# A change to a kernel

A Trainium2 kernel in Tile. Each change is traced through the code before it is run; then its result is given, and at the end why.

## The inputs

From the reference program:

~~~python
D_MODEL = 2048
BATCH = 1
SEQ = 512
DEPTH = 1
HEAD_DIM = 128
N_HEADS = D_MODEL // HEAD_DIM
N_FOX_HEADS = N_HEADS // 2
N_NSA_HEADS = N_HEADS - N_FOX_HEADS
NSA_GROUP = 4
NSA_KV_HEADS = N_NSA_HEADS // NSA_GROUP
D_MIX = (N_FOX_HEADS + N_NSA_HEADS) * HEAD_DIM
CMP_BLOCK = 32
CMP_STRIDE = 16
SLC_BLOCK = 64
SLC_TOPK = 16
WINDOW = 512
Q_BLOCK = 128
D_FF = -(-8 * D_MODEL // (3 * 256)) * 256
RMS_EPS = 1e-6
NEG_INF = -1e30
FORCE_SCORE = 1e9
FOX_W = N_FOX_HEADS * HEAD_DIM
NSA_W = N_NSA_HEADS * HEAD_DIM
KV_W = NSA_KV_HEADS * HEAD_DIM
IN_SPLITS = (FOX_W, FOX_W, FOX_W, N_FOX_HEADS, NSA_W, KV_W, KV_W, KV_W, KV_W, KV_W, KV_W, 3 * N_NSA_HEADS)
IN_WIDTH = sum(IN_SPLITS)
kernel_name = "hybrid_fox_nsa_parallel_heads"
_drawn_inputs = setup_inputs
def setup_inputs(seed: int = 0) -> dict:
    key = jax.random.key(seed)
    ks = jax.random.split(key, 20)
    f32 = jnp.float32
    nrm = lambda k, shape, s: jax.random.normal(k, shape, f32) * s
    gain = lambda k, shape: 1.0 + 0.02 * jax.random.normal(k, shape, f32)
    L = DEPTH
    return {
        "x": nrm(ks[0], (BATCH, SEQ, D_MODEL), 1.0),
        "attn_norm": gain(ks[1], (L, D_MODEL)),
        "w_in": nrm(ks[2], (L, D_MODEL, IN_WIDTH), D_MODEL ** -0.5),
        "fox_forget_bias": 3.0 + 0.5 * jax.random.normal(ks[3], (L, N_FOX_HEADS), f32),
        "fox_q_norm": gain(ks[4], (L, HEAD_DIM)),
        "fox_k_norm": gain(ks[5], (L, HEAD_DIM)),
        "nsa_q_norm": gain(ks[6], (L, HEAD_DIM)),
        "cmp_k_norm": gain(ks[7], (L, HEAD_DIM)),
        "slc_k_norm": gain(ks[8], (L, HEAD_DIM)),
        "win_k_norm": gain(ks[9], (L, HEAD_DIM)),
        "cmp_pos_k": nrm(ks[10], (L, CMP_BLOCK, HEAD_DIM), 0.02),
        "cmp_pos_v": nrm(ks[11], (L, CMP_BLOCK, HEAD_DIM), 0.02),
        "cmp_w_k": nrm(ks[12], (L, CMP_BLOCK, HEAD_DIM, HEAD_DIM), (CMP_BLOCK * HEAD_DIM) ** -0.5),
        "cmp_w_v": nrm(ks[13], (L, CMP_BLOCK, HEAD_DIM, HEAD_DIM), (CMP_BLOCK * HEAD_DIM) ** -0.5),
        "w_out": nrm(ks[14], (L, D_MIX, D_MODEL), D_MIX ** -0.5),
        "ffn_norm": gain(ks[15], (L, D_MODEL)),
        "w_gate": nrm(ks[16], (L, D_MODEL, D_FF), D_MODEL ** -0.5),
        "w_up": nrm(ks[17], (L, D_MODEL, D_FF), D_MODEL ** -0.5),
        "w_down": nrm(ks[18], (L, D_FF, D_MODEL), D_FF ** -0.5),
    }
def setup_inputs(seed=0):
    import zlib
    import numpy as np
    out = dict(_drawn_inputs(seed))
    spreads = {}
    factors = {'attn_norm': 4.775,
     'fox_q_norm': 8.0,
     'fox_k_norm': 8.0,
     'nsa_q_norm': 8.0,
     'cmp_k_norm': 8.0,
     'slc_k_norm': 8.0,
     'win_k_norm': 8.0,
     'cmp_pos_k': 31.684,
     'cmp_pos_v': 25.34,
     'ffn_norm': 3.953}
    for name, (base, spread) in spreads.items():
        noise = np.random.default_rng([zlib.crc32(name.encode()), seed]).standard_normal(out[name].shape)
        drawn = base * np.exp(spread * noise) if base else spread * noise
        out[name] = __import__('jax').numpy.asarray(drawn.astype(out[name].dtype))
    for name, factor in factors.items():
        out[name] = (out[name] * factor).astype(out[name].dtype)
    return out
~~~

## The kernel

This version passes the check below.

~~~python
from contextlib import ExitStack
import concourse.bass as bass
import concourse.tile as tile
from concourse import mybir
from concourse._compat import with_exitstack
from concourse.masks import make_identity
F32 = mybir.dt.float32
FR = mybir.dt.float32r
AF = mybir.ActivationFunctionType
OP = mybir.AluOpType
AX = mybir.AxisListType
PSUM = bass.MemoryType.PSUM
P = 128
D = 2048
T = 512
NK = D // P
HD = 128
NH = 8
NB = T // P
DFF = 5632
NF = DFF // P
NJ = NF // 2
NG = 4
HALF = 8
SCALE = HD ** -0.5
EPS = 1e-6
BIG = 1e30
FAR = 1e33
V_FQ, V_FK, V_NQ, V_CK, V_SK, V_WK = range(6)
V_AN = 6
V_FN = V_AN + NK
V_PK = V_FN + NK
V_PV = V_PK + 32
V_N = V_PV + 32
POFF = (0, 128, 384, 768)
TOFF = (0, 512, 1024, 896)
PROD = ((1, 2, 0, 0), (6, 1, 1, 0), (0, 0, 2, 0), (5, 5, 0, 1), (3, 4, 1, 1), (4, 3, 2, 1), (2, 6, 3, 0))
FORM = 2 * 7 * 256
@with_exitstack
def hybrid_layer(ctx: ExitStack, tc: tile.TileContext, xT, vec, ffb, wfg, wfirst, win, cmpw, wout, wgu, wdn, out):
    nc = tc.nc
    pers = ctx.enter_context(tc.tile_pool(name="pers", bufs=1))
    att = ctx.enter_context(ExitStack())
    wst_ = ctx.enter_context(ExitStack())
    wpl = wst_.enter_context(tc.tile_pool(name="wpl", bufs=1, side="right"))
    oxp = att.enter_context(tc.tile_pool(name="oxp", bufs=1))
    ap_ = att.enter_context(tc.tile_pool(name="att", bufs=1))
    ps = ctx.enter_context(tc.tile_pool(name="ps", bufs=1, space=PSUM))
    nc.scalar.preload_act_table_set("natural_log_exp_and_others")
    bigm = pers.tile([P, 16 * 2 * T], FR, name="bigm")
    def big(i):
        return bigm[:, i * 2 * T:(i + 1) * 2 * T].rearrange("p (s t) -> p s t", s=2)
    def ftile(name):
        return pers.tile([P, T], F32, tag="f", name=name, bufs=4)
    def split(dst, src, scale=None, neg=None):
        if scale is None:
            nc.scalar.activation(dst[:, 0], src, AF.Copy)
            nc.vector.tensor_tensor(dst[:, 1], src, dst[:, 0].bitcast(F32), op=OP.subtract)
        else:
            nc.scalar.activation(dst[:, 0], src, AF.Copy, scale=scale)
            nc.vector.scalar_tensor_tensor(dst[:, 1], src, scale, dst[:, 0].bitcast(F32),
                                           op0=OP.mult, op1=OP.subtract)
    def load_w(src, name):
        n = src.shape[-1]
        st = wpl.tile([P, HALF * P], F32, tag="ws", name=f"ws_{name}", bufs=3)
        nc.sync.dma_start(st[:, :n], src)
        wp = wpl.tile([P, 2, HALF * P], FR, tag="wp", name=f"wp_{name}", bufs=2)
        split(wp[:, :, :n], st[:, :n])
        return wp
    def mm3(o, lh, ll, rh, rl, start, stop):
        nc.tensor.matmul(o, lh, rh, start=start, stop=False)
        nc.tensor.matmul(o, lh, rl, start=False, stop=False)
        nc.tensor.matmul(o, ll, rh, start=False, stop=stop)
    def run(steps):
        for _ in steps:
            pass
    def weave(main, side, n, m, d=0, r=0):
        done = 0
        for i, _ in enumerate(main):
            while done * (n - d) < (i + 1 - d) * (m - r) and next(side, side) is not side:
                done += 1
        run(side)
    def gemm_steps(o, srcs, mov, name):
        k = 0
        for j, src in enumerate(srcs):
            wp = load_w(src, f"{name}_{j}")
            for kk in range(src.shape[-1] // P):
                s = slice(kk * P, (kk + 1) * P)
                mm3(o, wp[:, 0, s], wp[:, 1, s], mov[k][:, 0, :], mov[k][:, 1, :],
                    k == 0, k == len(mov) - 1)
                k += 1
                yield
        assert k == len(mov)
    def gemm(*args):
        run(gemm_steps(*args))
    vt = pers.tile([P, V_N], F32, name="vt")
    nc.scalar.dma_start(vt, vec)
    def v1(i):
        return vt[:, i:i + 1]
    ident = pers.tile([P, P], F32, name="ident")
    make_identity(nc, ident)
    onesf = ftile("onesf")[:, :P]
    nc.vector.memset(onesf, 1.0)
    ones = pers.tile([P, P], FR, name="ones")
    nc.vector.tensor_copy(ones, onesf)
    identr = ap_.tile([P, NH], FR, name="identr")
    nc.vector.tensor_copy(identr, ident[:, :NH])
    def rsqrt(dst, src, n, tmp):
        nc.scalar.activation(dst, src, AF.Ln, scale=1.0 / n, bias=EPS)
        nc.scalar.activation(dst, dst, AF.Exp, scale=-0.5)
        nc.scalar.activation(tmp, dst, AF.Square)
        nc.vector.scalar_tensor_tensor(tmp, src, n * EPS, tmp, op0=OP.add, op1=OP.mult)
        nc.vector.tensor_scalar(tmp, tmp, -0.5 / n, 1.5, op0=OP.mult, op1=OP.add)
        nc.vector.tensor_tensor(dst, dst, tmp, op=OP.mult)
    def colsum(o, src, fr):
        split(fr, src)
        nc.tensor.matmul(o, ones, fr[:, 0], start=True, stop=False)
        nc.tensor.matmul(o, ones, fr[:, 1], start=False, stop=True)
    xg = []
    acc = pers.tile([P, T], F32, name="acc")
    rstd = pers.tile([P, T], F32, name="rstd")
    def row_rstd(name):
        fr = big(15) if name == "r2" else ap_.tile([P, 2, T], FR, tag="fr", name=f"fr_{name}")
        o = ps.tile([P, T], F32, tag="m", name=f"ps_{name}")
        colsum(o, acc, fr)
        rsqrt(rstd, o, float(D), ftile(f"tmp_{name}"))
    E = ap_.tile([P, T], F32, tag="ck", name="E")
    nc.gpsimd.iota(E, pattern=[[-1, T]], base=384, channel_multiplier=1, allow_small_or_imprecise_dtypes=True)
    nc.gpsimd.affine_select(E, E, pattern=[[-1, T]], compare_op=OP.is_ge, fill=FAR, base=384, channel_multiplier=1)
    dc = ap_.tile([P, NB, 32], F32, name="dc")
    nc.gpsimd.iota(dc, pattern=[[P, NB], [-16, 32]], base=-31, channel_multiplier=1, allow_small_or_imprecise_dtypes=True)
    mc = ap_.tile([P, NB, 32], F32, name="mc")
    nc.vector.tensor_scalar(mc, dc, 0.0, None, op0=OP.is_ge)
    nc.gpsimd.affine_select(dc, dc, pattern=[[P, NB], [-16, 32]], compare_op=OP.is_ge, fill=FAR, base=-31, channel_multiplier=1)
    pc = []
    for g in range(2):
        t = ap_.tile([P, NB, 64], F32, name=f"pc{g}")
        nc.vector.memset(t, 0.0)
        pc.append(t)
    gneg = ap_.tile([P, 2], F32, name="gneg")
    nc.vector.tensor_scalar_mul(gneg[:, 0:1], v1(V_FQ), -SCALE)
    nc.vector.tensor_scalar_mul(gneg[:, 1:2], v1(V_NQ), -SCALE)
    nproj = [0]
    def scaled(z, name, early=False):
        t = oxp.tile([P, T], F32, tag="ox", name=f"t_{name}", bufs=16) if early else ftile(f"t_{name}")
        nc.vector.tensor_tensor(t, z, rstd, op=OP.mult)
        return t
    def proj(name):
        z = ps.tile([P, T], F32, tag="g", name=f"ps_{name}", bufs=2)
        i = nproj[0]
        nproj[0] += 1
        yield from gemm_steps(z, [win[i, 0], win[i, 1]], xg, name)
        return scaled(z, name)
    live = {}
    def normed(name, gain, tag, bufs):
        t = yield from proj(name)
        sq = ftile(f"sq_{name}")
        nc.scalar.activation(sq, t, AF.Square)
        yield
        fr = ap_.tile([P, 2, T], FR, tag="fr", name=f"fr_{name}")
        o = ps.tile([P, T], F32, tag="m", name=f"ss_{name}")
        colsum(o, sq, fr)
        yield
        y = ftile(f"y_{name}")
        rsqrt(y, o, float(HD), ftile(f"tmp_{name}"))
        nc.vector.scalar_tensor_tensor(t, t, gain, y, op0=OP.mult, op1=OP.mult)
        r = ap_.tile([P, 2, T], FR, tag=tag, name=name, bufs=bufs)
        split(r, t)
        live[name] = r
    def value(name):
        t = yield from proj(name)
        yield
        o = ps.tile([P, T], F32, tag="t", name=f"vT_{name}", bufs=2)
        for i in range(NB):
            nc.tensor.transpose(o[:, i * P:(i + 1) * P], t[:, i * P:(i + 1) * P], ident)
        r = ap_.tile([P, 2, T], FR, tag="kv", name=name, bufs=5)
        split(r, o)
        live[name] = r
    class Branch:
        def __init__(self, name, q, k, v, nbs, gcol):
            self.name, self.q, self.k, self.v, self.nbs, self.gcol = name, q, k, v, nbs, gcol
        def scores(self):
            name, q, k = self.name, self.q, self.k
            self.p = p = ap_.tile([P, 1280], F32, tag="p", name=f"p_{name}", bufs=2)
            st = ap_.tile([P, 3, NB], F32, tag="st", name=f"st_{name}", bufs=4)
            for i in reversed(range(NB)):
                n = P * (i + 1)
                s = ps.tile([P, T], F32, tag="s", name=f"s_{name}{i}", bufs=2)
                qs = slice(i * P, n)
                mm3(s[:, :n], q[:, 0, qs], q[:, 1, qs], k[:, 0, :n], k[:, 1, :n], True, True)
                pi = p[:, POFF[i]:POFF[i] + n]
                nc.vector.tensor_tensor_reduce(pi, s[:, :n], self.nbs(i), 1.0, 3e38, OP.add, OP.min, st[:, 0, i:i + 1])
                nc.scalar.activation(pi, pi, AF.Exp, scale=-1.0, bias=st[:, 0, i:i + 1], accum_out=st[:, 1, i:i + 1])
                yield
            nc.vector.tensor_scalar_max(st[:, 2], st[:, 1], 1e-30)
            nc.vector.reciprocal(st[:, 2], st[:, 2])
            if self.gcol is not None:
                nc.vector.tensor_tensor(st[:, 2], st[:, 2], gate[:, :, self.gcol], op=OP.mult)
            for i in reversed(range(NB)):
                pi = p[:, POFF[i]:POFF[i] + P * (i + 1)]
                nc.vector.tensor_scalar_mul(pi, pi, st[:, 2, i:i + 1])
        def transposes(self):
            name, p = self.name, self.p
            self.pt = pt = ap_.tile([P, 2, 1280], FR, tag="pt", name=f"pt_{name}")
            for js in ((0,), (1, 3), (2,)):
                b = ps.tile([P, T], F32, tag="t", name=f"pT_{name}{js[0]}", bufs=2)
                o0 = TOFF[js[0]]
                w = 0
                for j in js:
                    for i in range(j, NB):
                        c = TOFF[j] - o0 + (i - j) * P
                        nc.tensor.transpose(b[:, c:c + P], p[:, POFF[i] + j * P:POFF[i] + (j + 1) * P], ident)
                        w += P
                split(pt[:, :, o0:o0 + w], b[:, :w])
                yield
        def pv(self, o, start, stop):
            v, pt = self.v, self.pt
            for n, j in enumerate((0, 1, 3, 2)):
                c = slice(TOFF[j], TOFF[j] + T - j * P)
                vs = slice(j * P, (j + 1) * P)
                mm3(o[:, j * P:], v[:, 0, vs], v[:, 1, vs], pt[:, 0, c], pt[:, 1, c],
                    start and n == 0, stop and n == NB - 1)
                yield
    oT = {}
    def keep(h, o):
        oT[h] = oxp.tile([P, T], F32, tag="ox", name=f"o{h}", bufs=16)
        nc.scalar.activation(oT[h], o, AF.Copy)
    def windows(which, pos):
        for half in range(2):
            if half == 0:
                xb = [ap_.tile([P, 2, T], FR, tag="q", name=f"xb_{which}{hl}", bufs=2) for hl in range(2)]
                xb = [b.rearrange("p g t -> p (g t)") for b in xb]
            else:
                xb = ap_.tile([P, 2, 1280], FR, tag="pt", name=f"xb_{which}")
                xb = [xb[:, hl, :2 * T] for hl in range(2)]
            for g in range(2):
                c = slice(g * T, (g + 1) * T)
                tmp = ftile(f"xt_{which}{half}{g}")
                pv = vt[:, None, pos + 16 * half:pos + 16 * half + 16].to_broadcast([P, 32, 16])
                nc.vector.tensor_tensor(tmp.rearrange("p (n l) -> p n l", l=16),
                                        tokens[which][g].rearrange("p (n l) -> p n l", l=16), pv, op=OP.add)
                nc.scalar.activation(xb[0][:, c], tmp, AF.Copy)
                nc.vector.tensor_tensor(xb[1][:, c], tmp, xb[0][:, c].bitcast(F32), op=OP.subtract)
                yield
            live[which, half] = xb
    def compress(which):
        z = ps.tile([P, 2, P], F32, tag="m", name=f"z_{which}")
        wi = 0 if which == "kc" else 4
        for b in range(8):
            st = oxp.tile([P, T], F32, tag="ox", name=f"ws_{which}{b}", bufs=16)
            nc.sync.dma_start(st, cmpw[wi + b // 2, :, b % 2 * T:(b % 2 + 1) * T])
            wp = ap_.tile([P, 2, T], FR, tag="kv", name=f"wp_{which}{b}", bufs=5)
            split(wp, st)
            for jj in range(4):
                l = 4 * b + jj
                xh, xl = live[which, l // 16]
                m = 64 if l < 16 else 63
                ws = slice(jj * P, (jj + 1) * P)
                at = bass.ds(l, m, step=16)
                nc.tensor.matmul(z[:m], xh[:, at], wp[:, :, ws], start=(l == 0), stop=False)
                nc.tensor.matmul(z[:m, 0], xl[:, at], wp[:, 0, ws], start=False, stop=(l == 31))
                yield
        r = ftile(f"zs_{which}")[:64, :P]
        nc.scalar.activation(r, z[:64, 0], AF.Copy)
        nc.vector.tensor_tensor(r, r, z[:64, 1], op=OP.add)
        if which == "kc":
            zks = ftile("zks")[:64, :P]
            ss = ap_.tile([64, 4], F32, name="ss")
            nc.scalar.activation(zks, r, AF.Square, accum_out=ss[:, 0:1])
            rsqrt(ss[:, 1:2], ss[:, 0:1], float(HD), ss[:, 2:3])
            nc.vector.tensor_scalar_mul(zks, r, ss[:, 1:2])
            yield
            zkT = ps.tile([P, 64], F32, tag="t", name="zkT", bufs=2)
            nc.tensor.transpose(zkT, zks, ident[:64, :64])
            split(Kc, zkT, v1(V_CK))
        else:
            split(Vc, r)
    def compressed(h, q, o):
        g = h // 4
        slope = 2.0 ** -(h + 1)
        s = ps.tile([P, NB, 64], F32, tag="m", name=f"sc{h}")
        gs = slice(32 * g, 32 * g + 32)
        for i in range(NB):
            qs = slice(i * P, (i + 1) * P)
            nc.tensor.matmul(s[:, i, :], q[:, 0, qs], Kc[:, :, gs], start=True, stop=False)
            nc.tensor.matmul(s[:, i, 32:64], q[:, 1, qs], Kc[:, 0, gs], start=False, stop=True)
        t = ap_.tile([P, NB, 32], F32, tag="ct", name=f"ct{h}", bufs=2)
        st = ap_.tile([P, 3, NB], F32, tag="st", name=f"stc{h}", bufs=4)
        nc.vector.scalar_tensor_tensor(t, dc, slope, s[:, :, 0:32], op0=OP.mult, op1=OP.add)
        nc.vector.tensor_tensor(t, t, s[:, :, 32:64], op=OP.add)
        nc.vector.tensor_reduce(st[:, 0], t, axis=AX.X, op=OP.min)
        nc.vector.tensor_tensor(t, t, st[:, 0, :, None].to_broadcast([P, NB, 32]), op=OP.subtract)
        nc.scalar.activation(t, t, AF.Exp, scale=-1.0)
        nc.vector.tensor_tensor(t, t, mc, op=OP.mult)
        nc.vector.tensor_reduce(st[:, 1], t, axis=AX.X, op=OP.add)
        nc.vector.tensor_scalar_max(st[:, 2], st[:, 1], 1e-30)
        nc.vector.reciprocal(st[:, 2], st[:, 2])
        nc.vector.tensor_tensor(st[:, 2], st[:, 2], gate[:, :, 3 * h], op=OP.mult)
        nc.vector.tensor_tensor(pc[g][:, :, gs], t, st[:, 2, :, None].to_broadcast([P, NB, 32]), op=OP.mult)
        yield
        b = ps.tile([P, T], F32, tag="t", name=f"pcT{h}", bufs=2)
        for i in range(NB):
            nc.tensor.transpose(b[:64, i * P:(i + 1) * P], pc[g][:, i, :], ident)
        pt = ap_.tile([P, 2, T], FR, tag="fr", name=f"ptc{h}")
        split(pt[:64], b[:64])
        yield
        mm3(o, Vc[:, 0], Vc[:, 1], pt[:64, 0], pt[:64, 1], False, False)
        yield
    gate = ap_.tile([P, NB, 24], F32, name="gate")
    cumr = ap_.tile([P, 2, T], FR, name="cumr")
    ncq = ap_.tile([P, NB, NH], F32, name="ncq")
    Kc = ap_.tile([P, 2, 64], FR, name="Kc")
    Vc = ap_.tile([64, 2, P], FR, name="Vc")
    tokens = {}
    def gates():
        tp = ps.tile([P, NB, 64], F32, tag="t", name="ps_fgT", bufs=2)
        for i in range(NB):
            nc.tensor.transpose(tp[:, i, :], tokens["fg"][:64, i * P:(i + 1) * P], ident[:64, :64])
        yield
        tf = ftile("tf")[:, :NB * 32].rearrange("p (i c) -> p i c", c=32)
        nc.scalar.activation(tf, tp[:, :, :32], AF.Copy)
        nc.vector.tensor_tensor(tf, tf, tp[:, :, 32:], op=OP.add)
        bf = ap_.tile([P, NH], F32, name="bf")
        nc.sync.dma_start(bf, bass.AP(tensor=ffb.tensor, offset=ffb.offset, ap=[[0, P], [1, NH]]))
        nc.scalar.activation(gate, tf[:, :, 8:32], AF.Exp, scale=-1.0)
        nc.vector.tensor_scalar_add(gate, gate, 1.0)
        nc.vector.reciprocal(gate, gate)
        lf = ap_.tile([P, 3, NB, NH], F32, name="lf")
        nc.vector.tensor_tensor(lf[:, 0], tf[:, :, 0:8], bf[:, None, :].to_broadcast([P, NB, NH]), op=OP.add)
        nc.vector.scalar_tensor_tensor(lf[:, 1], lf[:, 0], -1.0, lf[:, 0], op0=OP.mult, op1=OP.min)
        nc.scalar.activation(lf[:, 1], lf[:, 1], AF.Exp)
        nc.scalar.activation(lf[:, 1], lf[:, 1], AF.Ln, bias=1.0)
        nc.vector.scalar_tensor_tensor(lf[:, 2], lf[:, 0], 0.0, lf[:, 1], op0=OP.min, op1=OP.subtract)
        lfr = ap_.tile([P, 2, NB, NH], FR, name="lfr")
        split(lfr, lf[:, 2])
        tri = ap_.tile([P, T], FR, tag="fr", name="tri")
        trif = ftile("trif")
        nc.vector.memset(trif, 1.0)
        nc.gpsimd.affine_select(trif, trif, pattern=[[1, T]], compare_op=OP.is_ge, fill=0.0, base=0, channel_multiplier=-1)
        nc.vector.tensor_copy(tri, trif)
        yield
        cu = ps.tile([P, T], F32, tag="m", name="ps_cum")
        for j in range(NB):
            for hl in range(2):
                nc.tensor.matmul(cu[:NH, j * P:], lfr[:, hl, j, :], tri[:, :T - j * P],
                                 start=(j == 0 and hl == 0), stop=(j == NB - 1 and hl == 1))
        yield
        cum = ftile("cum")
        nc.vector.tensor_copy(cum[:NH], cu[:NH])
        split(cumr[:NH], cum[:NH])
        yield
        tq = ps.tile([P, NB, NH], F32, tag="t", name="ps_cq", bufs=2)
        for i in range(NB):
            nc.tensor.transpose(tq[:, i, :], cum[:NH, i * P:(i + 1) * P], ident[:NH, :NH])
        nc.vector.tensor_scalar_mul(ncq, tq, -1.0)
    def nsa(h):
        g = h // 4
        q = live.pop(f"qn{h}")
        nb = ap_.tile([P, T], F32, tag="nb", name=f"nb{h}", bufs=2)
        nc.gpsimd.tensor_scalar(nb, E, 2.0 ** -(h + 1), 0.0, op0=OP.mult, op1=OP.add)
        o = ps.tile([P, T], F32, tag="o", name=f"on{h}")
        s, w = [Branch(f"{b}{h}", q, live[f"k{m}{g}"], live[f"v{m}{g}"],
                       lambda i: nb[:, T - P * (i + 1):], 3 * h + c)
                for b, m, c in (("s", "s", 1), ("w", "w", 2))]
        c = compressed(h, q, o)
        yield from s.scores()
        yield from w.scores()
        next(c)
        yield
        yield from s.transposes()
        next(c)
        yield
        yield from s.pv(o, True, False)
        yield from c
        yield from w.transposes()
        yield from w.pv(o, False, True)
        keep(NH + h, o)
    def fox(h):
        q, k, v = [live.pop(f"{m}f{h}") for m in "qkv"]
        b = ps.tile([P, T], F32, tag="m", name=f"ck{h}")
        for hl in range(2):
            nc.tensor.matmul(b, identr[:NH, h:h + 1].to_broadcast([NH, P]), cumr[:NH, hl],
                             start=(hl == 0), stop=(hl == 1))
        ck = ap_.tile([P, T], F32, tag="ck", name=f"ckb{h}")
        nc.scalar.activation(ck, b, AF.Copy)
        yield
        o = ps.tile([P, T], F32, tag="o", name=f"of{h}")
        def nbs(i):
            n = P * (i + 1)
            nb = ap_.tile([P, T], F32, tag="nb", name=f"nbf{h}{i}", bufs=2)
            nc.gpsimd.tensor_scalar(nb[:, :n], ck[:, :n], ncq[:, i, h:h + 1], 1.0, op0=OP.add, op1=OP.mult)
            nc.gpsimd.affine_select(nb[:, n - P:n], nb[:, n - P:n], pattern=[[-1, P]], compare_op=OP.is_ge,
                                    fill=BIG, base=0, channel_multiplier=1)
            return nb[:, :n]
        f = Branch(f"f{h}", q, k, v, nbs, None)
        yield from f.scores()
        yield from f.transposes()
        yield from f.pv(o, True, True)
        keep(h, o)
    def chain(*gens):
        for g in gens:
            yield from g
    def nsa_q(h):
        return normed(f"qn{h}", gneg[:, 1:2], "q", 2)
    def fox_qkv(h):
        yield from normed(f"qf{h}", gneg[:, 0:1], "q", 2)
        yield from normed(f"kf{h}", v1(V_FK), "kv", 5)
        yield from value(f"vf{h}")
    first = [ps.tile([P, T], F32, tag=tag, name=f"ps_first{i}", bufs=n)
             for i, (tag, n) in enumerate((("s", 2), ("s", 2), ("t", 2), ("t", 2), ("o", 1)))]
    for k in range(NK):
        xs = oxp.tile([P, T], F32, tag="ox", name=f"x_{k}", bufs=16)
        nc.sync.dma_start(xs, xT[k])
        ws = oxp.tile([P, T], F32, tag="ox", name=f"w0_{k}", bufs=16)
        nc.sync.dma_start(ws, wfirst[k])
        t = big(k)
        split(t, xs, v1(V_AN + k))
        wp = wpl.tile([P, 2, HALF * P], FR, tag="wp", name=f"w0p_{k}", bufs=2)
        split(wp[:, :, :T], ws)
        if k == 0:
            wst = wpl.tile([P, HALF * P], F32, tag="ws", name="ws_fg", bufs=3)[:, :NK * 32]
            nc.sync.dma_start(wst, wfg)
            wst = wst.rearrange("p (k c) -> p k c", c=32)
            wf = wpl.tile([P, NK, 2, 32], FR, tag="wp", name="wf", bufs=2)
            nc.scalar.activation(wf[:, :, 0], wst, AF.Copy)
            nc.vector.tensor_tensor(wf[:, :, 1], wst, wf[:, :, 0].bitcast(F32), op=OP.subtract)
        for j in range(4):
            c = slice(j * P, (j + 1) * P)
            mm3(first[j], wp[:, 0, c], wp[:, 1, c], t[:, 0], t[:, 1], k == 0, k == NK - 1)
        for hl in range(2):
            nc.tensor.matmul(first[4][:64], wf[:, k], t[:, hl], start=(k == 0 and hl == 0),
                             stop=(k == NK - 1 and hl == 1))
        if k == 0:
            nc.scalar.activation(acc, xs, AF.Square)
        else:
            sq = ftile(f"sq{k}")
            nc.scalar.activation(sq, xs, AF.Square)
            nc.vector.tensor_tensor(acc, acc, sq, op=OP.add)
        xg.append(t)
    ks0 = normed("ks0", v1(V_SK), "kv", 5)
    next(ks0)
    row_rstd("r1")
    def unload():
        for j, which in enumerate(("kc", "vc")):
            tokens[which] = []
            for g in range(2):
                tokens[which].append(scaled(first[2 * j + g], f"{which}{g}", True))
                yield
        fg = oxp.tile([P, T], F32, tag="ox", name="fg", bufs=16)
        nc.vector.tensor_tensor(fg[:64], first[4][:64], rstd[:64], op=OP.mult)
        tokens["fg"] = fg
        yield
    N, NS, F, FS = 18, 26, 53, 12
    weave(ks0, unload(), N, 5, 9)
    weave(value("vs0"), windows("kc", V_PK), N - 1, 4, 4)
    weave(normed("kw0", v1(V_WK), "kv", 5), chain(compress("kc"), windows("vc", V_PV)), N, 37)
    weave(value("vw0"), compress("vc"), N - 1, 32)
    weave(nsa_q(0), gates(), N, 4, 2)
    for h in range(3):
        weave(nsa_q(h + 1), nsa(h), N, NS, 7, 17)
    weave(normed("ks1", v1(V_SK), "kv", 5), nsa(3), N, NS, 7, 17)
    run(value("vs1"))
    run(normed("kw1", v1(V_WK), "kv", 5))
    run(value("vw1"))
    run(nsa_q(4))
    for h in range(4, 7):
        weave(nsa_q(h + 1), nsa(h), N, NS, 7, 17)
    weave(chain(normed("qf0", gneg[:, 0:1], "q", 2), normed("kf0", v1(V_FK), "kv", 5)), nsa(7), 2 * N, NS, 6)
    run(value("vf0"))
    for h in range(NH - 1):
        weave(fox_qkv(h + 1), fox(h), F, FS, 4, 0)
    last = fox(NH - 1)
    order = list(range(NH, 2 * NH)) + list(range(NH))
    om = []
    for i, h in enumerate(order[:-1]):
        t = big(i)
        split(t, oT[h])
        om.append(t)
    run(last)
    t = big(NK - 1)
    split(t, oT[NH - 1])
    om.append(t)
    att.close()
    ffp = ctx.enter_context(tc.tile_pool(name="ffp", bufs=1, reuse_waits="tile"))
    dr = ctx.enter_context(tc.tile_pool(name="dr", bufs=1, space=bass.MemoryType.DRAM))
    x1d = [dr.tile([P, T], F32, name=f"x1d{n}") for n in range(NK)]
    ad = [dr.tile([P, 2, T], F32, name=f"ad{j}") for j in range(NJ)]
    formm = ffp.tile([P, 6 * FORM], FR, name="formm")
    def cut(m, at, n):
        return m[:, at:at + n]
    where = [(formm, i * FORM) for i in range(6)] + [(bigm, 0), (bigm, 3 * FORM)]
    forms = [cut(m, at, FORM).rearrange("p (s f t) -> p s f t", s=2, f=7) for m, at in where]
    def make_forms(pair, raw):
        nc.vector.tensor_tensor(raw[:, 3:5], raw[:, 7:8].to_broadcast([P, 2, 256]), raw[:, 0:3:2], op=OP.subtract)
        nc.vector.tensor_tensor(raw[:, 5], raw[:, 4], raw[:, 0], op=OP.subtract)
        nc.vector.tensor_tensor(raw[:, 6], raw[:, 5], raw[:, 1], op=OP.add)
        split(forms[pair].rearrange("p s f t -> p s (f t)"), raw[:, 0:7].rearrange("p f t -> p (f t)"))
    for m in range(NK):
        pair, second = m // 2, m % 2
        n = pair + HALF * second
        z = ps.tile([P, T], F32, tag="g", name=f"po{n}", bufs=2)
        steps = gemm_steps(z, [wout[n, 0], wout[n, 1]], om, f"o{n}")
        if m == NK - 1:
            for _ in range(4):
                next(steps)
            make_forms(HALF - 2, late)
        run(steps)
        xr = ftile(f"xr{n}")
        nc.sync.dma_start(xr, xT[n])
        t = ftile(f"x1_{n}")
        nc.vector.tensor_tensor(t, z, xr, op=OP.add)
        nc.scalar.dma_start(x1d[n], t)
        if not second:
            raw = ffp.tile([P, 8, 256], F32, tag="r", name=f"raw{pair}", bufs=2)
        nc.scalar.activation(raw[:, 1:3] if second else raw[:, 0:8:7], t.rearrange("p (h t) -> p h t", h=2), AF.Copy,
                             scale=v1(V_FN + n))
        sq = xr
        nc.scalar.activation(sq, t, AF.Square)
        if m == 0:
            nc.vector.tensor_copy(acc, sq)
        else:
            nc.vector.tensor_tensor(acc, acc, sq, op=OP.add)
        if second:
            if pair == HALF - 2:
                late = raw
            else:
                make_forms(pair, raw)
    cnt = [0, 0]
    wst_.close()
    fpl = ctx.enter_context(tc.tile_pool(name="fpl", bufs=1, side="right", reuse_waits="tile"))
    def hl_tile():
        cnt[1] += 1
        return cut(bigm, FORM * (2 - cnt[1] % 2), FORM)
    def group(src):
        i = cnt[0]
        cnt[0] += 1
        pool, tag, bufs = (ffp, "r", 2) if i % 3 else (fpl, "r0", 1)
        r = pool.tile([P, 8, 256], F32, tag=tag, name=f"r{i}", bufs=bufs)
        w = hl_tile().rearrange("p (s f c) -> p s f c", s=2, f=7)
        nc.sync.dma_start(r[:, 0:4].rearrange("p f c -> p (f c)"), src)
        nc.vector.tensor_tensor(r[:, 4:6], r[:, 1:3], r[:, 0:1].to_broadcast([P, 2, 256]), op=OP.add)
        nc.vector.tensor_tensor(r[:, 6], r[:, 4], r[:, 2], op=OP.add)
        nc.vector.tensor_tensor(r[:, 7], r[:, 6], r[:, 3], op=OP.add)
        split(w.rearrange("p s f c -> p s (f c)"), r[:, 1:8].rearrange("p f c -> p (f c)"))
        return w
    def evict(q, name):
        c = fpl.tile([P, 2, T], F32, tag="c", name=f"c_{name}", bufs=4)
        live[name] = c
        e = ftile(f"e_{name}")
        s1, v = e[:, 0:256], e[:, 256:512]
        u = c[:, 0, 256:512]
        nc.scalar.activation(s1, q[2][:, 0:256], AF.Copy)
        nc.vector.tensor_tensor(c[:, 0].rearrange("p (h t) -> p h t", h=2), q[0].rearrange("p (h t) -> p h t", h=2),
                                s1[:, None, :].to_broadcast([P, 2, 256]), op=OP.add)
        yield
        nc.vector.tensor_tensor(v, q[2][:, 256:512], u, op=OP.subtract)
        nc.vector.tensor_tensor(c[:, 1].rearrange("p (h t) -> p h t", h=2), q[1].rearrange("p (h t) -> p h t", h=2),
                                v[:, None, :].to_broadcast([P, 2, 256]), op=OP.add)
        yield
        nc.vector.tensor_tensor(u, u, q[1][:, 256:512], op=OP.subtract)
        nc.vector.tensor_tensor(u, q[3][:, 0:256], u, op=OP.add)
    def gate_out(j, q):
        if j == 0:
            row_rstd("r2")
        yield from evict(q, f"g{j}")
        g = live[f"g{j}"]
        nc.vector.tensor_tensor(g, g, rstd[:, None, :].to_broadcast([P, 2, T]), op=OP.mult)
        nc.scalar.activation(g, g, AF.Silu)
        yield
    def up_out(j, q):
        yield from evict(q, f"u{j}")
        g, u = live.pop(f"g{j}"), live.pop(f"u{j}")
        nc.vector.tensor_tensor(u, u, g, op=OP.mult)
        nc.scalar.dma_start(ad[j], u)
        yield
    SETS = (("s", "s", "t", "t"), ("g", "g", "o", "m"))
    BUFS = {"s": 2, "t": 2, "g": 2, "o": 1, "m": 1}
    pending = iter(())
    for j in range(NJ):
        for which in range(2):
            if j == 0 and which == 1:
                next(pending)
            q = [ps.tile([P, T], F32, tag=tag, name=f"q{which}{j}_{i}", bufs=BUFS[tag])
                 for i, tag in enumerate(SETS[which])]
            for g in range(NG):
                w = group(wgu[which, j, g])
                for kk in range(2):
                    k = 2 * g + kk
                    a = forms[k]
                    cs = slice(kk * P, (kk + 1) * P)
                    for fa, fb, b, h in PROD:
                        o = q[b][:, h * 256:(h + 1) * 256]
                        for n, (wp, xp) in enumerate(((0, 0), (0, 1), (1, 0))):
                            nc.tensor.matmul(o, w[:, wp, fb, cs], a[:, xp, fa], start=(k == 0 and h == 0 and n == 0),
                                             stop=(k == HALF - 1 and n == 2), skip_group_check=True)
                next(pending, None)
            run(pending)
            pending = (up_out if which else gate_out)(j, q)
    def wdown(p, k):
        st = fpl.tile([P, HALF * P], F32, tag="c", name=f"wd{p}_{k}", bufs=4)
        wp = hl_tile()[:, :2 * HALF * P].rearrange("p (s c) -> p s c", s=2)
        nc.sync.dma_start(st, wdn[p, k])
        split(wp, st)
        return wp
    def adown(p, k):
        if k % 2 == 0:
            live["a"] = ffp.tile([P, 2, T], F32, tag="r", name=f"a{p}_{k}", bufs=2)
            nc.sync.dma_start(live["a"], ad[k // 2])
        t = cut(formm, (p * NF + k) % 21 * 2 * T, 2 * T).rearrange("p (s t) -> p s t", s=2)
        split(t, live["a"][:, k % 2])
        return t
    for p in range(2):
        z = [ps.tile([P, T], F32, tag=tag, name=f"pd{p}{i}", bufs=BUFS[tag])
             for i, tag in enumerate(SETS[0] + SETS[1])]
        for k in range(0, NF, 2):
            wa = []
            for kk in (k, k + 1):
                wp = wdown(p, kk)
                wa.append((kk, wp, adown(p, kk)))
                if kk == 0 and p == 0:
                    next(pending)
            order = [(x, n) for h in range(2) for x in wa for n in range(4 * h, 4 * h + 4)]
            if 0 < k < NF - 2:
                order = [(x, n) for x in wa for n in range(HALF)]
            for (kk, wp, a), n in order:
                c = slice(n * P, (n + 1) * P)
                mm3(z[n], wp[:, 0, c], wp[:, 1, c], a[:, 0], a[:, 1], kk == 0, kk == NF - 1)
            run(pending)
        for n in range(HALF):
            m = p * HALF + n
            xr = ftile(f"x1r{m}")
            nc.sync.dma_start(xr, x1d[m])
            y = ftile(f"y{m}")
            nc.vector.tensor_tensor(y, z[n], rstd, op=OP.mult)
            nc.vector.tensor_tensor(y, y, xr, op=OP.add)
            nc.sync.dma_start(out[m], y)
def _tiles(w, np):
    k, n = w.shape
    w = w.reshape(2, k // (2 * P), P, n // P, P)
    return np.ascontiguousarray(w.transpose(3, 0, 2, 1, 4)).reshape(n // P, 2, P, -1)
def _blocks(w, np):
    w = w.reshape(2, NG, 2, P, -1, 2, P)
    w = np.stack([w[0, ..., 1, :], w[0, ..., 0, :], w[1, ..., 1, :], w[1, ..., 0, :]])
    return np.ascontiguousarray(w.transpose(4, 1, 3, 0, 2, 5)).reshape(-1, NG, P, 4 * 2 * P)
def kernel(x, attn_norm, w_in, fox_forget_bias, fox_q_norm, fox_k_norm, nsa_q_norm, cmp_k_norm, slc_k_norm,
           win_k_norm, cmp_pos_k, cmp_pos_v, cmp_w_k, cmp_w_v, w_out, ffn_norm, w_gate, w_up, w_down):
    import numpy as np
    import concourse.bacc as bacc
    from concourse.bass_utils import run_bass_kernel_spmd
    def f(a):
        return np.asarray(a)[0]
    wi = f(w_in)
    cut = {}
    at = 0
    for name, width in (("qf", 1024), ("kf", 1024), ("vf", 1024), ("ff", 8), ("qn", 1024), ("kc", 256), ("vc", 256),
                        ("ks", 256), ("vs", 256), ("kw", 256), ("vw", 256), ("gt", 24)):
        cut[name] = at
        at += width
    names = []
    for g in range(2):
        names += [(m, g) for m in ("ks", "vs", "kw", "vw")] + [("qn", 4 * g + r) for r in range(4)]
    for h in range(NH):
        names += [("qf", h), ("kf", h), ("vf", h)]
    cols = [wi[:, cut[m] + P * i:cut[m] + P * (i + 1)] for m, i in names]
    fg = np.concatenate([wi[:, cut["ff"]:cut["ff"] + 8], wi[:, cut["gt"]:cut["gt"] + 24]], axis=1)
    vec = np.concatenate(
        [np.stack([f(a) for a in (fox_q_norm, fox_k_norm, nsa_q_norm, cmp_k_norm, slc_k_norm, win_k_norm)], axis=1),
         f(attn_norm).reshape(NK, P).T, f(ffn_norm).reshape(NK, P).T, f(cmp_pos_k).T, f(cmp_pos_v).T], axis=1)
    wo = f(w_out).reshape(2, NH * P, D)[::-1].reshape(D, D)
    cw = [f(w).reshape(4, 8, P, P).transpose(0, 2, 1, 3).reshape(4, P, 8 * P) for w in (cmp_w_k, cmp_w_v)]
    wd = f(w_down).reshape(NF, P, 2, HALF * P).transpose(2, 0, 1, 3)
    arrays = {
        "xT": f(x).T.reshape(NK, P, T),
        "vec": vec,
        "ffb": f(fox_forget_bias),
        "wfg": fg.reshape(NK, P, 32).transpose(1, 0, 2).reshape(P, NK * 32),
        "wfirst": wi[:, cut["kc"]:cut["kc"] + 4 * P].reshape(NK, P, 4 * P),
        "win": _tiles(np.concatenate(cols, axis=1), np),
        "cmpw": np.concatenate(cw, axis=0),
        "wout": _tiles(wo, np),
        "wgu": np.stack([_blocks(f(w_gate), np), _blocks(f(w_up), np)]),
        "wdn": wd,
    }
    arrays = {n: np.ascontiguousarray(a) for n, a in arrays.items()}
    nc = bacc.Bacc("TRN2", target_bir_lowering=False, num_devices=1)
    args = [nc.dram_tensor(n, a.shape, mybir.dt.from_np(a.dtype), kind="ExternalInput").ap()
            for n, a in arrays.items()]
    args.append(nc.dram_tensor("out", (NK, P, T), F32, kind="ExternalOutput").ap())
    with tile.TileContext(nc) as tc:
        hybrid_layer(tc, *args)
    r = run_bass_kernel_spmd(nc, [arrays], core_ids=[0])
    y = r.results[0]["out"]
    return np.ascontiguousarray(y.reshape(D, T).T)[None]
~~~

## The check

Each version is built for the chip and then run in the instruction-level simulator with its race detector on. The run must end, and the outputs must be finite and agree with the reference within bounds. A version can fail by a data race, a semaphore race, a deadlock, NaN or inf, wrong values, a read of memory that it has not written, or a refusal by the build. The simulator fills memory that was never written with NaN and refuses most reads of bytes that still belong to an earlier tile. Tile gives a tile its slot at its first write; tiles of one tag take their slots in the order in which the code first writes them, while other ready work may be reordered; a deadlock over slots is found when the kernel is built. The race detector takes semaphore waits and drains, with what follows from them, as order. Queue order serves between TensorE's matmuls and transposes, except in the row-tile case below; on another engine it does not order a compute instruction's write after an earlier compute instruction's read, whatever the distance. It also counts as data races, when nothing orders them, two engines on one PSUM bank and 32-partition quadrant, reads included; two matmuls from different row tiles of one tiling mode into one bank and quadrant; and two Pool instructions in which different Q7 cores both read or both write the same 16 partitions, the cores being counted from each operand's start partition. A wait on an engine's compute instruction covers its earlier compute instructions. Most reads of SBUF or PSUM bytes last written under another tensor's name are refused, padding included.

## Change 1, to the kernel above

~~~diff
--- before.py
+++ after.py
@@ -41,12 +41,14 @@
     nc = tc.nc
     pers = ctx.enter_context(tc.tile_pool(name="pers", bufs=1))
     att = ctx.enter_context(ExitStack())
+    ctx.enter_context(tc.tile_pool(name="pad", bufs=1, side="right")).tile([P, 16], F32, name="pad")
     wst_ = ctx.enter_context(ExitStack())
     wpl = wst_.enter_context(tc.tile_pool(name="wpl", bufs=1, side="right"))
     oxp = att.enter_context(tc.tile_pool(name="oxp", bufs=1))
     ap_ = att.enter_context(tc.tile_pool(name="att", bufs=1))
     ps = ctx.enter_context(tc.tile_pool(name="ps", bufs=1, space=PSUM))
     nc.scalar.preload_act_table_set("natural_log_exp_and_others")
+    vt = pers.tile([P, V_N], F32, name="vt")
     bigm = pers.tile([P, 16 * 2 * T], FR, name="bigm")
     def big(i):
         return bigm[:, i * 2 * T:(i + 1) * 2 * T].rearrange("p (s t) -> p s t", s=2)
@@ -93,7 +95,6 @@
         assert k == len(mov)
     def gemm(*args):
         run(gemm_steps(*args))
-    vt = pers.tile([P, V_N], F32, name="vt")
     nc.scalar.dma_start(vt, vec)
     def v1(i):
         return vt[:, i:i + 1]
@@ -120,7 +121,7 @@
     acc = pers.tile([P, T], F32, name="acc")
     rstd = pers.tile([P, T], F32, name="rstd")
     def row_rstd(name):
-        fr = big(15) if name == "r2" else ap_.tile([P, 2, T], FR, tag="fr", name=f"fr_{name}")
+        fr = ap_.tile([P, 2, T], FR, tag="fr", name=f"fr_{name}")
         o = ps.tile([P, T], F32, tag="m", name=f"ps_{name}")
         colsum(o, acc, fr)
         rsqrt(rstd, o, float(D), ftile(f"tmp_{name}"))
@@ -528,15 +529,15 @@
     cnt = [0, 0]
     wst_.close()
     fpl = ctx.enter_context(tc.tile_pool(name="fpl", bufs=1, side="right", reuse_waits="tile"))
-    def hl_tile():
-        cnt[1] += 1
-        return cut(bigm, FORM * (2 - cnt[1] % 2), FORM)
+    def ctile(name):
+        return fpl.tile([P, 2, T], F32, tag="c", name=name, bufs=4)
+    spare = [ctile(f"c_{i}") for i in range(4)]
     def group(src):
         i = cnt[0]
         cnt[0] += 1
         pool, tag, bufs = (ffp, "r", 2) if i % 3 else (fpl, "r0", 1)
         r = pool.tile([P, 8, 256], F32, tag=tag, name=f"r{i}", bufs=bufs)
-        w = hl_tile().rearrange("p (s f c) -> p s f c", s=2, f=7)
+        w = cut(bigm, FORM * (1 + i % 2), FORM).rearrange("p (s f c) -> p s f c", s=2, f=7)
         nc.sync.dma_start(r[:, 0:4].rearrange("p f c -> p (f c)"), src)
         nc.vector.tensor_tensor(r[:, 4:6], r[:, 1:3], r[:, 0:1].to_broadcast([P, 2, 256]), op=OP.add)
         nc.vector.tensor_tensor(r[:, 6], r[:, 4], r[:, 2], op=OP.add)
@@ -544,7 +545,7 @@
         split(w.rearrange("p s f c -> p s (f c)"), r[:, 1:8].rearrange("p f c -> p (f c)"))
         return w
     def evict(q, name):
-        c = fpl.tile([P, 2, T], F32, tag="c", name=f"c_{name}", bufs=4)
+        c = spare.pop() if spare else ctile(f"c_{name}")
         live[name] = c
         e = ftile(f"e_{name}")
         s1, v = e[:, 0:256], e[:, 256:512]
@@ -559,9 +560,16 @@
         yield
         nc.vector.tensor_tensor(u, u, q[1][:, 256:512], op=OP.subtract)
         nc.vector.tensor_tensor(u, q[3][:, 0:256], u, op=OP.add)
+    def row_rstd2(os):
+        fr = big(15)
+        split(fr, acc)
+        tmp = ftile("tmp_r2")
+        for h, o in enumerate(os):
+            c = slice(h * 256, (h + 1) * 256)
+            for hl in range(2):
+                nc.tensor.matmul(o, ones, fr[:, hl, c], start=False, stop=(hl == 1), skip_group_check=True)
+            rsqrt(rstd[:, c], o, float(D), tmp[:, c])
     def gate_out(j, q):
-        if j == 0:
-            row_rstd("r2")
         yield from evict(q, f"g{j}")
         g = live[f"g{j}"]
         nc.vector.tensor_tensor(g, g, rstd[:, None, :].to_broadcast([P, 2, T]), op=OP.mult)
@@ -573,13 +581,11 @@
         nc.vector.tensor_tensor(u, u, g, op=OP.mult)
         nc.scalar.dma_start(ad[j], u)
         yield
-    SETS = (("s", "s", "t", "t"), ("g", "g", "o", "m"))
+    SETS = (("s", "s", "t", "o"), ("g", "g", "m", "t"))
     BUFS = {"s": 2, "t": 2, "g": 2, "o": 1, "m": 1}
     pending = iter(())
     for j in range(NJ):
         for which in range(2):
-            if j == 0 and which == 1:
-                next(pending)
             q = [ps.tile([P, T], F32, tag=tag, name=f"q{which}{j}_{i}", bufs=BUFS[tag])
                  for i, tag in enumerate(SETS[which])]
             for g in range(NG):
@@ -593,12 +599,15 @@
                         for n, (wp, xp) in enumerate(((0, 0), (0, 1), (1, 0))):
                             nc.tensor.matmul(o, w[:, wp, fb, cs], a[:, xp, fa], start=(k == 0 and h == 0 and n == 0),
                                              stop=(k == HALF - 1 and n == 2), skip_group_check=True)
+                if j == 0 and which == 1 and g == 1:
+                    row_rstd2([sets[0][3][:, 256:512], q[3][:, 256:512]])
                 next(pending, None)
             run(pending)
+            sets = [q]
             pending = (up_out if which else gate_out)(j, q)
     def wdown(p, k):
         st = fpl.tile([P, HALF * P], F32, tag="c", name=f"wd{p}_{k}", bufs=4)
-        wp = hl_tile()[:, :2 * HALF * P].rearrange("p (s c) -> p s c", s=2)
+        wp = cut(formm, (p * NF + k) % 6 * 4 * T, 4 * T).rearrange("p (s c) -> p s c", s=2)
         nc.sync.dma_start(st, wdn[p, k])
         split(wp, st)
         return wp
@@ -606,34 +615,47 @@
         if k % 2 == 0:
             live["a"] = ffp.tile([P, 2, T], F32, tag="r", name=f"a{p}_{k}", bufs=2)
             nc.sync.dma_start(live["a"], ad[k // 2])
-        t = cut(formm, (p * NF + k) % 21 * 2 * T, 2 * T).rearrange("p (s t) -> p s t", s=2)
+        t = cut(formm, 24 * T + (p * NF + k) % 9 * 2 * T, 2 * T).rearrange("p (s t) -> p s t", s=2)
         split(t, live["a"][:, k % 2])
         return t
     for p in range(2):
         z = [ps.tile([P, T], F32, tag=tag, name=f"pd{p}{i}", bufs=BUFS[tag])
              for i, tag in enumerate(SETS[0] + SETS[1])]
-        for k in range(0, NF, 2):
-            wa = []
-            for kk in (k, k + 1):
-                wp = wdown(p, kk)
-                wa.append((kk, wp, adown(p, kk)))
-                if kk == 0 and p == 0:
-                    next(pending)
-            order = [(x, n) for h in range(2) for x in wa for n in range(4 * h, 4 * h + 4)]
-            if 0 < k < NF - 2:
-                order = [(x, n) for x in wa for n in range(HALF)]
-            for (kk, wp, a), n in order:
-                c = slice(n * P, (n + 1) * P)
-                mm3(z[n], wp[:, 0, c], wp[:, 1, c], a[:, 0], a[:, 1], kk == 0, kk == NF - 1)
-            run(pending)
-        for n in range(HALF):
+        def finish(n):
             m = p * HALF + n
-            xr = ftile(f"x1r{m}")
-            nc.sync.dma_start(xr, x1d[m])
+            if n % 4 == 0:
+                live["x"] = fpl.tile([P, 4, T], F32, tag="r0", name=f"x1r{m}", bufs=1)
+                for i in range(4):
+                    nc.sync.dma_start(live["x"][:, i], x1d[m + i])
             y = ftile(f"y{m}")
             nc.vector.tensor_tensor(y, z[n], rstd, op=OP.mult)
-            nc.vector.tensor_tensor(y, y, xr, op=OP.add)
+            nc.vector.tensor_tensor(y, y, live["x"][:, n % 4], op=OP.add)
             nc.sync.dma_start(out[m], y)
+        def block(ks, parts, last=False):
+            wa = []
+            for k in ks:
+                wp = wdown(p, k)
+                wa.append((k, wp, adown(p, k)))
+                if p == 0:
+                    next(pending, None)
+            for ns in parts:
+                for k, wp, a in wa:
+                    for n in ns:
+                        c = slice(n * P, (n + 1) * P)
+                        mm3(z[n], wp[:, 0, c], wp[:, 1, c], a[:, 0], a[:, 1], k == 0, k == NF - 1)
+                if last:
+                    for n in ns:
+                        finish(n)
+        halves = [range(4), range(4, HALF)]
+        block((0, 1), halves)
+        for k in range(2, NF - 4, 2):
+            block((k, k + 1), [range(HALF)])
+        run(pending)
+        if p == 0:
+            block(range(NF - 4, NF - 2), [range(HALF)])
+            block(range(NF - 2, NF), halves, True)
+        else:
+            block(range(NF - 4, NF), [(n,) for n in range(HALF)], True)
 def _tiles(w, np):
     k, n = w.shape
     w = w.reshape(2, k // (2 * P), P, n // P, P)
~~~

### Trace

1. The diff, in order.
- A pool `pad` on the right side, with one `[P, 16]` tile. `vt` moves ahead of `bigm`.
- `row_rstd` loses its `big(15)` arm, leaving tag `fr` for `r1`.
- `hl_tile` goes. Four `c` tiles are made early as `spare`. `group` takes its `bigm` offset from `i`.
- `row_rstd2` writes `big(15)`, two half banks and `rstd`. `gate_out` no longer calls `row_rstd`.
- `SETS` becomes `(s,s,t,o)` and `(g,g,m,t)`. The extra `next(pending)` goes, and `row_rstd2` is called at j=0, which=1, g=1.
- `wdown` and `adown` both cut `formm`.
- The down phase becomes `block` and `finish`, with x1 loaded through tag `r0`.

2. Is there space? The first phase, per partition:
- `pers`: 65536+8192+416+512+512+2048+2048 = 79264.
- `wpl`: 12288+16384 = 28672. `oxp`: 32768.
- `ap_`: identr 32, fr 4096, ck 2048, dc 512, mc 512, pc 2048, gneg 32, q 8192, kv 20480, p 10240, st 256, pt 10240, nb 4096, ss 32, ct 1024, gate 384, cumr 4096, ncq 128, Kc 512, Vc 1024, bf 32, lf 384, lfr 256 = 70656.

The sum is 211360, and `pad` makes 211424. The Trainium skill's SBUF page leaves about 208 KiB, which is 212992. The output projection phase holds 79264 + 16384 + 86016 + 28672 + 64 = 210400. Both fit. The right side stacks `pad`, then `wpl`, then `fpl` after `wst_.close()`, so the nesting holds. Nobody reads `pad`.

3. Does moving `vt` expose a read? `nc.scalar.dma_start(vt, vec)` still precedes every `v1`. Its 416 bytes leave `bigm` element-aligned.

4. `spare`: `pop()` yields c_3, c_2, c_1, c_0 for g0, u0, g1, u1. A slot comes at first write, so creation order is harmless. `c_g2` is made after `up_out(1)` ends, when both g1 and u1 are dead. Four slots are enough.

5. `group` offsets: i=0 gives FORM, i=1 gives 2*FORM and i=2 gives FORM, the sequence `hl_tile` gave. These span 3584..10752 of `bigm`. Form 6 is 0..3584, form 7 is 10752..14336 and `big(15)` is 15360..16384. No overlap. `big(15)` was last read as `om[15]` in the output projection, which is earlier code on the same tile, so the write in `split(fr, acc)` is ordered.

6. Are the borrowed PSUM halves free? `PROD` touches b=3 only through `(2, 6, 3, 0)`, so columns 256..511 of `q[3]` belong to no product. `evict` reads `q[3][:, 0:256]` alone. At the call, `sets` is `[q]` from which=0, so `sets[0][3]` is the tag `o` tile. Its evictor has taken one step (after g=0) and reads `q[3]` only in its third, so the tile is live. The `o` bank is next written at j=1.

7. What do the written bits do with `start=False`? In each bank b=3 the first product at k=0, n=0 has start true. By the Trainium skill's PSUM page it clears the whole 2 KiB bank over all four quadrants, and later matmuls set only the columns they write. Columns 256..511 remain clear. Then hl=0 overwrites and hl=1 accumulates, giving the sum of high and low parts. The later h=0 products of g=2 and g=3 find their own bits set and keep adding. No start follows in that bank during the group, since k==0 occurs once.

8. Could TensorE take the row-sum matmuls before the clearing one? Their inputs `ones` and `fr` may be ready early, and the columns are disjoint. The call comes after g=0 and g=1 of that set, so in code order the start precedes. Two TensorE writes into one bank keep queue order. The h=1 products of b=0 lean on the same relation, but with equal readiness, so they are weaker evidence. This is the place least closed by printed lines.

9. Bank conflicts: `rsqrt` reads `q[3][:, 256:512]` on ScalarE and VectorE while g=2 writes the lower half. These are different engines on one tile's bank, so the framework inserts waits. The instructions have one PSUM input each: `src` in PSUM, `tmp` in SBUF. Legal.

10. Is `rstd` ready for `gate_out(0)`? In which=1 the steps are: g=0, evict part 1; g=1, `row_rstd2` then part 2; g=2, part 3 followed by the multiply with `rstd`. Both halves of `rstd` are written before that. `acc` is complete after m=15.

11. `formm` in the down phase: weights occupy `x % 6 * 2048`, at most 12288. Activations start at 24T = 12288 and take 9*1024 = 9216, ending at 21504 = 6*FORM exactly. The final block of p=1 holds four of each, within 6 and 9. Overwriting the forms waits for matmuls that are earlier code.

12. Can slots deadlock at the handover? The last set (g,g,m,t) is held by `up_out(21)`. Block (0,1) advances it twice. The matmuls to z[4..7] then need g,g,m,t, while part 3, reading `q[1]` and `q[3]`, is coded at k=2. Does part 3 need those matmuls? Before it come `wdown(2)` and `adown(2)`. The `c` tag holds g21, wd0, u21, wd1, and wd0 frees after its split. The `r` tag has a second slot. `formm` 4096..6144 and 14336..15360 were read only by the up group. None waits on z[4..7], so VectorE can finish part 3 and the banks free. The old code also coded z[5] before part 2.

13. Later trips: k runs 2..39, then 40..41 and 42..43 for p=0, or 40..43 for p=1. Each k occurs once per n, start at 0 and stop at 43. `ad[21]` is stored at k=2 and read at 42. k=40 is even, so `live["a"]` is fresh.

14. `finish`: n=0 loads x1 0..3, n=4 loads 4..7 into the single `r0` slot after n=3's read, which is earlier code. `[P,4,T]` is 8192 bytes, equal to the old `r0` tile. The closures use the current `p` and `z`. In p=1, z[n] starts after p=0's `finish(n)`. No cycle appears.

15. Weighing: no certain fault emerged. The riskiest new access is the `start=False` matmul into `q[3][:, 256:512]`. It is closed by the k=0 start in the same bank together with TensorE queue order. The handover in step 12 is second. The forecast is that the version passes.

Verdict before the run: it passes the check (chance of passing: 80 in 100).

### Result

The version passed the check. It also gave the right result on a Trainium2 chip.

## Why change 1 passed

A near version deadlocked:

~~~text
DeadlockException: Deadlock detected!
Tile ps_r2_7562 (needed by I-7565, InstMatmult from kernel.py::118) is waiting for a slot of tag 'm' of pool 'ps' (bufs=1); all of that tag's slots are held by q10_2_7462.
Tile q01_0_7681 (needed by I-7692, InstMatmult from kernel.py::594) is waiting for a slot of tag 's' of pool 'ps' (bufs=2); all of that tag's slots are held by q00_0_7260, q00_1_7261.
Tile q01_2_7683 (needed by I-7698, InstMatmult from kernel.py::594) is waiting for a slot of tag 't' of pool 'ps' (bufs=2); all of that tag's slots are held by q00_2_7262, q10_3_7463.
[cut]
~~~

From that version to this one:

~~~diff
--- before.py
+++ after.py
@@ -122,5 +122,5 @@
     rstd = pers.tile([P, T], F32, name="rstd")
     def row_rstd(name):
-        fr = big(15) if name == "r2" else ap_.tile([P, 2, T], FR, tag="fr", name=f"fr_{name}")
+        fr = ap_.tile([P, 2, T], FR, tag="fr", name=f"fr_{name}")
         o = ps.tile([P, T], F32, tag="m", name=f"ps_{name}")
         colsum(o, acc, fr)
@@ -561,8 +561,14 @@
         nc.vector.tensor_tensor(u, u, q[1][:, 256:512], op=OP.subtract)
         nc.vector.tensor_tensor(u, q[3][:, 0:256], u, op=OP.add)
+    def row_rstd2(os):
+        fr = big(15)
+        split(fr, acc)
+        tmp = ftile("tmp_r2")
+        for h, o in enumerate(os):
+            c = slice(h * 256, (h + 1) * 256)
+            for hl in range(2):
+                nc.tensor.matmul(o, ones, fr[:, hl, c], start=False, stop=(hl == 1), skip_group_check=True)
+            rsqrt(rstd[:, c], o, float(D), tmp[:, c])
     def gate_out(j, q):
-        if j == 0:
-            yield
-            row_rstd("r2")
         yield from evict(q, f"g{j}")
         g = live[f"g{j}"]
@@ -594,6 +600,9 @@
                             nc.tensor.matmul(o, w[:, wp, fb, cs], a[:, xp, fa], start=(k == 0 and h == 0 and n == 0),
                                              stop=(k == HALF - 1 and n == 2), skip_group_check=True)
+                if j == 0 and which == 1 and g == 1:
+                    row_rstd2([sets[0][3][:, 256:512], q[3][:, 256:512]])
                 next(pending, None)
             run(pending)
+            sets = [q]
             pending = (up_out if which else gate_out)(j, q)
     def wdown(p, k):
~~~

The easiest place to break was the second row sum, which needs PSUM while two product sets are live. The near version ran `row_rstd("r2")` after a bare `yield`, so its tile of tag `m` needed its first write while `q10_2`, the `"m"` entry of `SETS[1]`, held that one slot. The message names this pair. `q10_2` is freed only after its products of g=2 and g=3 and a later `up_out(0)`, all coded after the `ps_r2` matmuls. Likely the stalled gate eviction also explains the waits of `q01_0` and `q01_2`, since `q00_0`, `q00_1` and `q00_2` stayed held. The kernel before the change escaped because its extra `next(pending)` ran `row_rstd` before the second set took `m`.

This version requests no PSUM slot for the sum. It passes `[sets[0][3][:, 256:512], q[3][:, 256:512]]`, columns that no product uses, since only `(2, 6, 3, 0)` targets b=3. The deciding rule for the values is the Trainium skill's PSUM page: the k=0 start clears the bits of the whole bank, and a matmul without the flag overwrites clear columns. So `start=False` overwrites and then adds, and the products' partial sums in the other half survive.

The trace in hindsight. The forecast was right. Steps 6 and 7 decided it: free columns, a live bank, and one start per group.

Step 12 has false words: `formm` ranges "were read only by the up group". Range 4096..6144 lies in form 1 and 14336..15360 in form 4, and both the gate and the up sets read `forms[k]` for every j. The conclusion stands, because all those reads are earlier code and none waits for z[4..7]. Other numbers recount correctly, 211424 bytes and the 21504 end of `formm` included.

The pass settles the checker doubts of step 8 on matmul order and step 12 on the slot handover. The correct chip result agrees with step 7 about the written bits.

To carry over. When a side reduction is moved between interleaved matmul groups, check which PSUM slot it asks for and whether that holder's release is coded later. If it borrows part of a live bank instead, check that no product uses those columns and that the bank's only start precedes it.
